# A change to a kernel

A Trainium2 kernel in Tile. Each change is traced through the code before it is run; then its result is given, and at the end why.

## The inputs

From the reference program:

~~~python
D_MODEL = 1024
BATCH = 1
SEQ = 512
DEPTH = 1
PLE_DIM = 256
MIX_WIDTH = D_MODEL
ATTN_WIDTH = MIX_WIDTH // 2
SGU_WIDTH = MIX_WIDTH - ATTN_WIDTH
HEAD_DIM = 64
N_ATTN_HEADS = ATTN_WIDTH // HEAD_DIM
N_SGU_GROUPS = 4
SGU_GROUP_DIM = SGU_WIDTH // N_SGU_GROUPS
SGU_CHUNK = 128
DILATION_PAIRS = ((128, 1), (512, 4), (2048, 16))
QBLK = 128
D_FF = ((8 * D_MODEL + 3 * 256 - 1) // (3 * 256)) * 256
PROJ_COLS = 3 * ATTN_WIDTH + 2 * SGU_WIDTH
EPS = 1e-6
NEG = -1e30
DEPTH_2 = 2
N_MIXERS = 2
N_A_LAYERS = (DEPTH_2 + 1) // 2
N_B_LAYERS = DEPTH_2 // 2
Q_BLOCK = 128
SB_HEADS = 16
SB_HEAD_DIM = D_MODEL // SB_HEADS
DSA_HEADS = 16
DSA_LATENT = 128
DSA_V_DIM = D_MODEL // DSA_HEADS
IDX_HEADS = 8
IDX_DIM = 64
TOPK_MAX = 256
DSA_IN = DSA_HEADS * DSA_LATENT + DSA_LATENT + IDX_HEADS * IDX_DIM + IDX_DIM + IDX_HEADS
NUM_BUCKETS = 32
MAX_DISTANCE = 128
FFN_DIM = 2816
CONV_W = 3
RMS_EPS = 1e-6
NEG_2 = -1e30
_drawn_inputs = setup_inputs
def setup_inputs(seed=0):
    out = dict(first_inputs(seed))
    for name, value in second_inputs(seed + 1).items():
        if name != "x":
            out[name + "_2"] = value
    return out
def setup_inputs(seed=0):
    import zlib
    import numpy as np
    out = dict(_drawn_inputs(seed))
    spreads = {}
    factors = {'sgu_ln_g': 3.478,
     'sgu_ln_b': 6.822,
     'b_pe_gate': 8.0,
     'ada_b_2': 6.372,
     'norm_mix_2': 6.356,
     'norm_ffn_2': 4.896,
     'dsa_q_norm_2': 8.0,
     'dsa_k_norm_2': 8.0,
     'rel_bias_2': 5.067,
     'ffn_conv_b_2': 8.0}
    for name, (base, spread) in spreads.items():
        noise = np.random.default_rng([zlib.crc32(name.encode()), seed]).standard_normal(out[name].shape)
        drawn = base * np.exp(spread * noise) if base else spread * noise
        out[name] = __import__('jax').numpy.asarray(drawn.astype(out[name].dtype))
    for name, factor in factors.items():
        out[name] = (out[name] * factor).astype(out[name].dtype)
    return out
~~~

## The kernel

This version passes the check below. Parts that the changes do not touch are left out, as marked.

~~~python
import itertools
import math
from contextlib import ExitStack
import concourse.bass as bass
import concourse.tile as tile
from concourse import mybir
F32 = mybir.dt.float32
F32R = mybir.dt.float32r
BF16 = mybir.dt.bfloat16
AF = mybir.ActivationFunctionType
ALU = mybir.AluOpType
PSUM = bass.MemoryType.PSUM
P = 128
S = 512
NB = S // P
D = 1024
KD = D // P
DFF = 2816
KF = DFF // P
EPS = 1e-6
NEG = -1e30
SENT = -3.0e38
TOPK = 128
AH, SBH, DH, IH = 8, 16, 16, 8
UNIT = 1024
BANKS = {"mm": 3, "sc": 2, "po": 1}
COLS = {}
# ... lines 28 to 37 left out
NCOLS = _n
def t5_buckets():
    out = []
    for n in range(S):
        if n < 16:
            out.append(n)
        else:
            v = 16 + int(math.log(n / 16) / math.log(128 / 16) * 16)
            out.append(min(v, 31))
    return out
class K:
    def __init__(self, tc, a, stop=99):
        self.tc, self.nc, self.a, self.stop = tc, tc.nc, a, stop
        self.n = 0
        self.turn = 0
        self.last = None
    def t(self, pool, shape, dt=F32, tag="t", bufs=None):
        self.n += 1
        return pool.tile(list(shape), dt, name=f"{tag}_{self.n}", tag=tag, bufs=bufs)
    def order(self, on):
        self.last = [] if on else None
    def queue(self, ins):
        if self.last is not None:
            for before in self.last:
                self.tc.add_manual_dep(ins.ins, before.ins.name,
                                       mybir.DependencyInfo(mybir.DependencyClass.NoSync, mybir.DependencyReason.DATA),
                                       reason="issue order")
            self.last = [ins]
    def matmul(self, *args, **kw):
        self.queue(self.nc.tensor.matmul(*args, **kw))
    def transpose(self, *args):
        self.queue(self.nc.tensor.transpose(*args))
    def unit(self, src, widths=(512, 512), eng=None):
        nc = self.nc
        n, raw = sum(widths), src
        if src is not self.first:
            raw = self.t(self.wp, [P, UNIT], F32, "raw", bufs=4)
            nc.sync.dma_start(raw[:, :n], src[:, :n])
        out, c = [], 0
        for w in widths:
            hi = self.t(self.wp, [P, 512], F32R, "whi", bufs=7)
            lo = self.t(self.wp, [P, 512], F32R, "wlo", bufs=7)
            nc.scalar.copy(hi[:, :w], raw[:, c:c + w])
            (eng or nc.vector).tensor_sub(lo[:, :w], raw[:, c:c + w], hi[:, :w].bitcast(F32))
            out.append((hi, lo))
            c += w
        return out
    def mm3(self, out, wh, wl, xh, xl, start, stop):
        mm = self.matmul
        mm(out, wl, xh, start=start, stop=False)
        mm(out, wh, xh, start=False, stop=False)
        mm(out, wh, xl, start=False, stop=stop)
# ... lines 90 to 104 left out
    def slabs(self, pss, parts, xs, m=P, per=4, ks=None, n=None):
        for _ in self.slab_steps(pss, parts, xs, m, per, ks, n):
            pass
    def slab_steps(self, pss, parts, xs, m=P, per=4, ks=None, n=None):
        n = n or len(xs)
        pause = False
        for k in range(n) if ks is None else ks:
            xh, xl = xs[k]
            s = slice(k % per * m, k % per * m + m)
            for ps, w in zip(pss, parts):
                if pause:
                    yield
                pause = True
                hi, lo = w[k // per]
                self.mm3(ps, hi[:, s], lo[:, s], xh, xl, k == 0, k == n - 1)
    def tokmajor(self, pss, srcs, xs):
        for _ in self.tok_steps(pss, srcs, xs):
            pass
    def tok_steps(self, pss, srcs, xs):
        w = []
        for k in range(KD):
            xh, xl = xs(k) if callable(xs) else xs[k]
            if k % 2 == 0:
                w = self.unit(srcs[k // 2])
            hi, lo = w[k % 2]
            for tb in range(NB):
                ts = slice(tb * P, (tb + 1) * P)
                self.mm3(pss[tb], xh[:, ts], xl[:, ts], hi, lo, k == 0, k == KD - 1)
                if (k, tb) != (KD - 1, NB - 1):
                    yield
    def bank(self, tag):
        return self.t(self.pp, [P, S], F32, tag, bufs=BANKS[tag])
    def any_ps(self):
        self.turn = (self.turn + 1) % 5
        return self.bank("sc" if self.turn > 2 else "mm")
    def mm_ps(self):
        return self.bank("mm")
    def sc_ps(self):
        return self.bank("sc")
    def tr_ps(self):
        return self.t(self.pp, [P, 2, S], F32, "tt", bufs=1)[:, 0, :]
    def four(self):
        return [self.bank("mm"), self.bank("mm"), self.bank("mm"), self.bank("po")]
    def add_square(self, acc, src, pool=None, tag="acc", eng=None):
        if acc is None:
            return self.square(src, self.t(pool or self.sp, [P, S], F32, tag, bufs=1))
        (eng or self.nc.gpsimd).tensor_add(acc, acc, self.square(src))
        return acc
    def square(self, src, out=None):
        sq = self.t(self.sp, [P, S], F32, "sq", bufs=2) if out is None else out
        self.nc.scalar.activation(sq, src, AF.Square)
        return sq
    def rsqrt(self, x, tag="rc", bufs=3, scale=1.0, pool=None):
# ... lines 158 to 160 left out
        nc.vector.tensor_single_scalar(i, x.bitcast(mybir.dt.int32), 1, op=ALU.logical_shift_right)
        nc.vector.tensor_scalar(i, i, -1.0, float(0x5F3759DF), op0=ALU.mult, op1=ALU.add)
        y = i.bitcast(F32)
        t = self.t(self.sp, [P, 16], F32, "rst", bufs=2)[:, :n]
        for k in range(3):
            z = self.t(pool or self.sp, [P, n], F32, tag, bufs=bufs) if k == 2 else y
            nc.vector.tensor_mul(t, y, y)
            nc.vector.scalar_tensor_tensor(t, t, -0.5, x, op0=ALU.mult, op1=ALU.mult)
            nc.vector.scalar_tensor_tensor(z, t, 1.5, y, op0=ALU.add, op1=ALU.mult)
        if scale != 1.0:
            nc.vector.tensor_scalar(z, z, scale, None, op0=ALU.mult)
        return z
    def stats(self, src, ones, out=None):
        rc = self.norm_cols(src, ones)
        return rc, self.norm_rows(rc, out)
    def norm_cols(self, src, ones):
        nc = self.nc
        pc = self.tr_ps()
        for tb in range(NB):
            self.matmul(pc[:, tb:tb + 1], src[:, tb * P:(tb + 1) * P], ones[:, 0:1], start=True, stop=True)
        ms = self.t(self.sp, [P, NB], F32, "ms", bufs=2)
        nc.vector.tensor_scalar(ms, pc[:, :NB], EPS, None, op0=ALU.add)
        rc = self.t(self.sp, [P, NB], F32, "rc", bufs=3)
        nc.gpsimd.tensor_tensor(rc, ms, self.mhalf[:, :NB], op=ALU.pow)
        return rc
    def norm_rows(self, rc, out=None):
# ... lines 187 to 193 left out
        if out == "bc":
            R = self.t(self.cp, [P, D], F32, "bc", bufs=1)[:, :S]
        else:
            R = self.t(self.sp, [P, S], F32, "R", bufs=1) if out is None else out
        nc.vector.tensor_copy(R, pb)
        return R
    def split(self, src, i, kind="h", pool=None):
        pool = pool or self.xp
        hi = self.t(pool, [P, S], F32R, f"{kind}h{i}", bufs=1)
        lo = self.t(pool, [P, S], F32R, f"{kind}l{i}", bufs=1)
        self.nc.scalar.copy(hi, src)
        self.nc.vector.tensor_sub(lo, src, hi.bitcast(F32))
        return hi, lo
    def split_scaled(self, src, col, i, kind="h", pool=None):
        pool = pool or self.xp
        tags = (f"hl{2 * i}", f"hl{2 * i + 1}") if kind == "hl" else (f"{kind}h{i}", f"{kind}l{i}")
        hi, lo = (self.t(pool, [P, S], F32R, tag, bufs=1) for tag in tags)
        self.x3 = self.nc.scalar.activation(hi, src, AF.Copy, scale=col)
        self.nc.vector.scalar_tensor_tensor(lo, src, col, hi.bitcast(F32), op0=ALU.mult, op1=ALU.subtract)
        return hi, lo
    def col(self, name, i=0):
        c = COLS[name] + i
        return self.consts[:, c:c + 1]
    def build(self):
        tc, nc, a = self.tc, self.nc, self.a
        with ExitStack() as ctx:
            cp = ctx.enter_context(tc.tile_pool(name="const", bufs=1))
            self.wp = ctx.enter_context(tc.tile_pool(name="w", bufs=1))
            self.xp = ctx.enter_context(tc.tile_pool(name="x", bufs=1))
            self.sp = ctx.enter_context(tc.tile_pool(name="small", bufs=1))
            self.dp = ctx.enter_context(tc.tile_pool(name="dram", bufs=1, space=bass.MemoryType.DRAM))
            self.pp = ctx.enter_context(tc.tile_pool(name="banks", bufs=1, space=PSUM))
            self.cp = cp
            X = [self.t(self.xp, [P, S], F32, f"X{k}") for k in range(KD)]
# ... lines 228 to 235 left out
            self.ident = self.t(cp, [P, P], F32, "ident")
            nc.gpsimd.memset(self.ident, 0.0)
            nc.gpsimd.affine_select(self.ident, self.ident, pattern=[[-1, P]], compare_op=ALU.not_equal,
                                    fill=1.0, base=0, channel_multiplier=1)
            self.ones1k = self.t(cp, [P, 1], F32, "ones1k")
# ... lines 241 to 249 left out
            self.ada = iter(())
            self.mod = [self.t(cp, [P, 48], F32, f"mod{l}") for l in range(2)]
            self.A = [self.t(cp, [P, KD], F32, f"A{b}") for b in range(4)]
            self.bsh = [self.t(cp, [P, 4], F32, f"bsh{b}") for b in range(4)]
            X, M, R = self.mixer_a(X, raw)
            if self.stop == 1:
                for k in range(KD):
                    self.post(X, M, R, k)
                return self.dump(X)
# ... lines 259 to 272 left out
    def dump(self, X):
        for k in range(KD):
            self.nc.sync.dma_start(self.a["out"][:, k], X[k])
    def mixer_a(self, X, raw):
        tc, nc, a = self.tc, self.nc, self.a
        xs = []
        def take(k):
            if k > 1:
                nc.sync.dma_start(X[k], a["x"][:, k])
            xs.append(self.split_scaled(X[k], self.col("ln_pre_mix", k), k))
            return xs[k]
        with ExitStack() as ctx:
            mp = ctx.enter_context(tc.tile_pool(name="mixa", bufs=1))
            gctx = ctx.enter_context(ExitStack())
            pm2 = gctx.enter_context(tc.tile_pool(name="gate", bufs=1))
# ... lines 288 to 290 left out
            row = self.t(self.cp, [P, D], F32, "bc", bufs=1)[:1]
            nc.gpsimd.dma_start(row, a["c"])
            silu = nc.scalar.activation(row, row, AF.Silu)
            self.tc.add_manual_dep(silu.ins, self.x3.ins.name, mybir.DependencyInfo(mybir.DependencyClass.NoSync, mybir.DependencyReason.DATA), reason="issue order")
            self.c_row = self.dp.tile([1, D], F32, name="c_row", tag="c_row")
            nc.gpsimd.dma_start(self.c_row, row)
            acc = None
            for k in range(KD):
                acc = self.add_square(acc, X[k])
            rc0, R0 = self.stats(acc, self.ones1k)
            pv = self.four()
            self.tokmajor(pv, [w0[8 + i] for i in range(4)], xs)
            V = []
# ... lines 304 to 308 left out
            nc.scalar.dma_start(wmT, a["wsT"])
            nc.gpsimd.affine_select(wmT, wmT, pattern=[[0, 4], [1, P]], compare_op=ALU.is_ge, fill=0.0,
                                    base=0, channel_multiplier=-1)
            bsr = self.t(pm2, [1, 512], F32, "bsr")
# ... lines 313 to 326 left out
            lnr = self.t(pm2, [P, 16], F32, "lnr")
            nc.vector.tensor_scalar(lnr, mv[:, :, 1], EPS, None, op0=ALU.add)
            lnr2 = self.rsqrt(lnr, "lnr2", 1, pool=pm2)
            pr = self.sc_ps()
# ... lines 331 to 334 left out
            RB = self.t(pm2, [P, 4, P], F32, "RB")
            nc.scalar.copy(RB, pr.rearrange("p (g i) -> p g i", g=4))
            for tb in range(NB):
                for g in range(4):
                    gs, c = slice(g * P, (g + 1) * P), tb * 4 + g
                    nc.vector.tensor_scalar(zt[tb][:, gs], zt[tb][:, gs], mv[:, c, 0:1], lnr2[:, c:c + 1],
                                            op0=ALU.subtract, op1=ALU.mult)
            sacc, ms = None, [None] * 8
            for g in range(4):
# ... lines 344 to 353 left out
                nc.vector.scalar_tensor_tensor(m.rearrange("p (b i) -> p b i", b=NB),
                                               pmx.rearrange("p (b i) -> p b i", b=NB), self.col("sgu_ln_g"),
                                               RB[:, g:g + 1, :].to_broadcast([P, NB, P]), op0=ALU.mult, op1=ALU.add)
                nc.vector.tensor_mul(u, u, m)
                ms[4 + g] = self.split_scaled(u, self.col("sgu_out_norm", g), 4 + g, "m", mp)
                sacc = self.add_square(sacc, u, mp, "sacc")
            dist, base = self.dilated_bias(pm2, mp)
            gctx.close()
            at = ctx.enter_context(tc.tile_pool(name="atta", bufs=1))
# ... lines 363 to 365 left out
            def project(i, j):
                ps = self.mm_ps()
                yield from self.slab_steps([ps], [self.unit(w0[12 + 2 * i + j])], xs)
                if j == 0:
                    self.stack_q(qs[i % 2], ps, -0.125, R0)
                else:
                    ks[i] = self.stack_k(at, ps, R0)
            bias = {}
            def block(h, qb):
                if qb == 0:
                    bias[h] = self.t(at, [P, S], F32, "Bt", bufs=1)
                    nc.vector.scalar_tensor_tensor(bias[h], dist, 2.0 ** (-8.0 * (h + 1.0) / AH), base, op0=ALU.mult, op1=ALU.add)
                L = (qb + 1) * P
                ps = self.sc_ps()
                self.stacked(ps, qs[h // 2 % 2], ks[h // 2], h % 2, qb)
                sb = self.t(at, [P, S], F32, "sb", bufs=2)
                nm = self.t(at, [P, 1], F32, "nm", bufs=3)
                nc.vector.tensor_tensor_reduce(sb[:, :L], ps[:, :L], bias[h][:, S - L:], scale=1.0,
                                               scalar=3.0e38, op0=ALU.add, op1=ALU.min, accum_out=nm)
                return self.softmax(at, sb, nm, L, -1.0)
            def av(i, A):
                o, tr, mul = self.av(at, A, lambda kb, h: V[kb][:, (2 * i + h) * 64:(2 * i + h + 1) * 64], nc.scalar.copy)
                def end():
                    if i < 2:
                        ms[i] = self.split_scaled(o, self.col("attn_out_norm", i), i, "m", mp)
                    else:
                        ms[i] = self.split_scaled(o, self.col("attn_out_norm", i), i, "hl")
                    aacc[0] = self.add_square(aacc[0], o)
                return tr, mul, end
            M, macc = [], None
# ... lines 396 to 426 left out
            for n in range(8):
# ... lines 428 to 434 left out
                nc.vector.tensor_add(M[n], M[n], m)
                macc = self.add_square(macc, M[n], eng=nc.vector if n == 7 else None)
                if n:
                    nc.scalar.mul(M[n - 1], M[n - 1], self.col("ln_post_mix", n - 1))
            nc.scalar.mul(M[7], M[7], self.col("ln_post_mix", 7))
        _, R = self.stats(macc, self.ones1k, out="bc")
        return X, M, R
    def attend(self, pairs, block, av, filler, budget, ahead=0):
        A = None
# ... lines 444 to 446 left out
        for i in range(-1, pairs):
# ... lines 448 to 463 left out
            A = nxt
# ... lines 465 to 467 left out
    def stack_q(self, out, src, scale, R=None):
        nc = self.nc
        if R is not None:
            f = self.t(self.sp, [P, S], F32, "sq", bufs=2)
            nc.vector.scalar_tensor_tensor(f, src, scale, R, op0=ALU.mult, op1=ALU.mult)
            src, scale = f, 1.0
        for h in range(2):
            hs, other = slice(h * 64, h * 64 + 64), slice(64 - h * 64, 128 - h * 64)
            nc.scalar.activation(out[hs, h, :], src[hs], AF.Copy, scale=scale)
            nc.vector.scalar_tensor_tensor(out[other, h, :], src[hs], scale, out[hs, h, :].bitcast(F32),
                                           op0=ALU.mult, op1=ALU.subtract)
    def stack_k(self, pool, src, R=None):
        nc = self.nc
# ... lines 481 to 485 left out
        for h in range(2):
            hs, other = slice(h * 64, h * 64 + 64), slice(64 - h * 64, 128 - h * 64)
            nc.scalar.copy(k[hs, h, 0, :], src[hs])
            nc.vector.tensor_sub(k[hs, h, 1, :], src[hs], k[hs, h, 0, :].bitcast(F32))
            nc.sync.dma_start(k[other, h].bitcast(F32), k[hs, h].bitcast(F32))
        return k
    def stacked(self, ps, q, k, h, qb, stop=True):
        n = max((qb + 1) * P, 256)
        for j in (1, 0):
            self.matmul(ps[:, :n], q[:, h, qb * P:(qb + 1) * P], k[:, h % k.shape[1], j, :n], start=j == 1, stop=stop and j == 0)
    def post(self, X, M, R, k):
        self.nc.vector.tensor_mul(M[k], M[k], R)
        self.nc.vector.tensor_add(X[k], X[k], M[k])
    def dilated_bias(self, pool, keep):
        nc = self.nc
        dist = self.t(keep, [P, S], F32, "dist")
        nc.gpsimd.iota(dist, pattern=[[-1, S]], base=S - P, channel_multiplier=1, allow_small_or_imprecise_dtypes=True)
        cnt = self.t(pool, [P, S], F32, "cnt")
        nc.vector.memset(cnt, 0.0)
        nc.vector.tensor_scalar(cnt, dist, 128.0, None, op0=ALU.is_le)
        for r in (4, 16):
            eq = self.t(pool, [P, S], F32, "eq", bufs=1)
            di = self.t(pool, [P, S], mybir.dt.int32, "di", bufs=1)
            nc.gpsimd.iota(di, pattern=[[-1, S]], base=S, channel_multiplier=1)
            nc.vector.tensor_single_scalar(di, di, r - 1, op=ALU.bitwise_and)
            nc.vector.tensor_copy(eq, di)
# ... lines 512 to 514 left out
        t2 = self.t(pool, [P, S], F32, "lt2")
        nc.vector.tensor_scalar(base, cnt, 0.0, 1e30, op0=ALU.is_equal, op1=ALU.mult)
        for c in (2, 3):
            nc.vector.tensor_scalar(t2, cnt, float(c), -math.log(c), op0=ALU.is_equal, op1=ALU.mult)
            nc.vector.tensor_add(base, base, t2)
        nc.gpsimd.affine_select(base, base, pattern=[[-1, S]], compare_op=ALU.is_ge, fill=1e30,
                                base=S - P, channel_multiplier=1)
        return dist, base
    def softmax(self, pool, sb, nm, L, sign):
        nc = self.nc
        e = self.t(pool, [P, L], F32, f"A{L}", bufs=4)
        den = self.t(pool, [P, 1], F32, "den", bufs=3)
        nc.scalar.activation(e, sb[:, :L], AF.Exp, bias=nm, scale=sign, accum_out=den)
        rd = self.t(pool, [P, 1], F32, "rd", bufs=2)
        nc.vector.reciprocal(rd, den)
        nc.vector.tensor_scalar(e, e, rd, None, op0=ALU.mult)
        return e
    def av(self, pool, A, V, copy):
        nc = self.nc
        out, at = self.bank("po"), {}
        def tr(kb):
            n = S - kb * P
            pt = self.t(self.pp, [P, 2, S], F32, "tt", bufs=1)
            for h in range(2):
                for qb in range(kb, NB):
                    self.transpose(pt[:, h, (qb - kb) * P:(qb - kb + 1) * P], A[h][qb][:, kb * P:(kb + 1) * P], self.ident)
            at[kb] = self.t(pool, [P, 2, S], F32, "AT", bufs=2)
            if copy is None:
                nc.vector.tensor_copy(at[kb][:, 0, :n], pt[:, 0, :n])
                nc.scalar.copy(at[kb][:, 1, :n], pt[:, 1, :n])
            else:
                copy(at[kb][:, :, :n], pt[:, :, :n])
        def mul(kb):
            for h in range(2):
                self.matmul(out[h * 64:h * 64 + 64, kb * P:], V(kb, h), at[kb][:, h, :S - kb * P], start=kb == 0, stop=kb == NB - 1)
        return out, tr, mul
    def ffn_a(self, X, M, R):
        tc, nc, a = self.tc, self.nc, self.a
        acc, xs = None, []
        with tc.tile_pool(name="ffn", bufs=1) as fp:
            ps = self.four()
            w = self.units([a["w_gate_up"][i] for i in range(4)])
            for k in range(KD):
                self.post(X, M, R, k)
                xs.append(self.split_scaled(X[k], self.col("ln_pre_ffn", k), k))
            self.slabs(ps, w, xs)
            for k in range(KD):
                acc = self.add_square(acc, X[k])
            _, R = self.stats(acc, self.ones1k)
            self.ada = (step for l in range(2) for step in self.ada_steps(l))
            hs = []
            for n in range(KF):
                if n > 1:
                    for j in range(2):
                        ps.append(self.any_ps())
                        self.slabs(ps[-1:], [self.unit(a["w_gate_up"][2 * n + j])], xs)
                        self.step()
                pg, pu = ps[:2]
                ps = ps[2:]
                g = self.t(fp, [P, S], F32, "g", bufs=2)
                nc.vector.tensor_mul(g, pg, R)
                nc.scalar.activation(g, g, AF.Silu)
                u = self.t(fp, [P, S], F32, "u", bufs=2)
                nc.vector.tensor_mul(u, pu, R)
                nc.gpsimd.tensor_mul(g, g, u)
                hs.append(self.split(g, n, "H", fp))
            es = []
            for k in range(2):
                e = self.t(self.sp, [P, S], F32, "sq", bufs=2)
                nc.scalar.dma_start(e, a["p"][:, k])
                hi = self.t(fp, [P, S], F32R, "g", bufs=2)
                lo = self.t(fp, [P, S], F32R, "u", bufs=2)
                nc.scalar.copy(hi, e)
                nc.vector.tensor_sub(lo, e, hi.bitcast(F32))
                es.append((hi, lo))
            M, macc = [], None
            for n in range(8):
                ps = self.down(a["w_down"][n], hs)
                macc = self.add_square(macc, ps, eng=nc.vector if n == 7 else None)
                M.append(self.t(self.xp, [P, S], F32, f"hh{n}", bufs=1))
                nc.scalar.mul(M[n], ps, self.col("ln_post_ffn", n))
                self.step(3 if n < 6 else n == 6)
            _, R = self.stats(macc, self.ones1k, out="psum")
            E = []
            for n in range(8):
                if n % 4 == 0:
                    w = self.unit(a["w_pe_proj"][n // 4], (512, 512))
                ps = self.bank("sc" if n % 2 else "mm")
                hi, lo = w[n % 4 // 2]
                c = n % 2 * 256
                self.slabs([ps], [[(hi[:, c:], lo[:, c:])]], es)
                e = self.t(fp, [P, S], F32, f"Hh{n}", bufs=1)
                nc.scalar.copy(e, ps)
                E.append(e)
            ps = self.four()
            w = self.units([a["w_pe_gate"][i] for i in range(4)])
            xs = []
            for k in range(KD):
                self.post(X, M, R, k)
                xs.append(self.split(X[k], 8 + k, "H", fp))
            if self.stop == 2:
                return "stop"
            self.begin()
            for n in range(8):
                if n == 0:
                    self.slabs(ps, w, xs)
                elif n > 3:
                    ps = [self.mm_ps()]
                    self.slabs(ps, [self.unit(a["w_pe_gate"][n])], xs)
                g = self.t(fp, [P, S], F32, "g", bufs=2)
                nc.scalar.activation(g, ps.pop(0), AF.Sigmoid, bias=self.col("b_pe_gate", n))
                nc.vector.tensor_mul(g, g, E[n])
                nc.vector.tensor_add(X[n], X[n], g)
                self.finish(X, n, 0)
                self.step(n < 6)
    def down(self, src, hs):
        ps = self.any_ps()
        w = self.unit(src[:, :1024]) + self.unit(src[:, 1024:2048]) + self.unit(src[:, 2048:], (512, 256))
        self.slabs([ps], [w], hs)
        return ps
    def broadcast_row(self, src):
        cb = self.t(self.cp, [P, D], F32, "bc", bufs=1)
        self.nc.sync.dma_start(cb, src)
        return cb
    def step(self, n=1):
        for _ in range(n):
            next(self.ada, None)
    def dots(self, jobs):
        nc, raw = self.nc, None
        for i, (src, row, out) in enumerate(jobs):
            raw = self.t(self.wp, [P, D], F32, "ada", bufs=1)
            nc.sync.dma_start(raw, src)
            yield
            self.tc.keep_in_program_order(
                nc.vector.tensor_tensor_reduce(raw, raw, row, scale=1.0, scalar=0.0, op0=ALU.mult, op1=ALU.add, accum_out=out))
    def ada_steps(self, l):
        nc, a = self.nc, self.a
        crow = bass.AP(tensor=self.c_row.tensor, offset=self.c_row.offset, ap=[[0, P], [1, D]])
        cb = self.broadcast_row(crow)
        mod = self.mod[l]
        c = COLS[f"ada_b{l}"]
        def columns(f0, f1):
            yield from self.dots([(a["ada_w"][l, f], cb, mod[:, f:f + 1]) for f in range(f0, f1)])
            nc.vector.tensor_add(mod[:, f0:f1], mod[:, f0:f1], self.consts[:, c + f0:c + f1])
        yield from columns(0, 40)
        for j, norm in enumerate(("norm_mix", "norm_ffn")):
            cn = COLS[f"{norm}{l}"]
            nc.vector.scalar_tensor_tensor(self.A[2 * l + j], mod[:, 24 * j + 8:24 * j + 16], 1.0, self.consts[:, cn:cn + KD],
                                           op0=ALU.add, op1=ALU.mult)
        for _ in range(3):
            yield
        pt = self.tr_ps()
        self.transpose(pt[:40, :P], mod[:, :40], self.ident)
        rows = self.t(self.sp, [P, S], F32, "sq", bufs=2)[:40, :P]
        nc.scalar.copy(rows, pt[:40, :P])
        flat = self.dp.tile([40, P], F32, name=f"mods{l}", tag=f"mods{l}")
        nc.sync.dma_start(flat, rows)
        for j in range(2):
            b = 2 * l + j
            sh = self.broadcast_row(bass.AP(tensor=flat.tensor, offset=flat.offset + 24 * j * P, ap=[[0, P], [1, D]]))
            yield from self.dots([(a["w_first"][b, i], sh, self.bsh[b][:, i:i + 1]) for i in range(4)])
        cb = self.broadcast_row(crow)
        yield from columns(40, 48)
    def begin(self):
        self.acc, self.xd = None, []
    def finish(self, X, n, b):
        self.xd.append(self.split_scaled(X[n], self.A[b][:, n:n + 1], n))
        self.acc = self.add_square(self.acc, X[n])
    def residual(self, X, n, ps, l, gate, b):
        self.nc.vector.scalar_tensor_tensor(X[n], ps, self.mod[l][:, gate * 8 + n:gate * 8 + n + 1], X[n],
                                            op0=ALU.mult, op1=ALU.add)
        if b < 4:
            self.finish(X, n, b)
        else:
            self.nc.sync.dma_start(self.a["out"][:, n], X[n])
    def enter(self, X, b, ws):
        nc = self.nc
        pss = [self.bank("mm"), self.bank("mm"), self.bank("sc"), self.bank("po")]
        w = self.units(ws)
        self.slabs(pss, w, self.xd, ks=range(0, 2))
        rc = self.norm_cols(self.acc, self.ones1k)
        self.slabs(pss, w, self.xd, ks=range(2, 3))
        R = self.norm_rows(rc)
        self.slabs(pss, w, self.xd, ks=range(3, KD))
        def slab(i, out=None, raw=False):
            u = self.t(self.sp, [P, S], F32, "sq", bufs=2) if out is None else out
            nc.vector.tensor_mul(u, pss[i], R)
            if raw:
                return u, self.bsh[b][:, i:i + 1]
            nc.scalar.activation(u, u, AF.Identity, bias=self.bsh[b][:, i:i + 1])
            return u
        mod, sh = self.mod[b // 2], 24 * (b % 2)
        def operand(pool, tag):
            xs = []
            for k in range(KD):
                hi = self.t(self.xp, [P, S], F32R, f"hh{k}", bufs=1)
                lo = self.t(self.xp, [P, S], F32R, f"hl{k}", bufs=1)
                f = self.t(pool, [P, S], F32, tag(k), bufs=1)
                (nc.gpsimd if k % 4 else nc.vector).tensor_mul(f, X[k], R)
                nc.vector.tensor_scalar(f, f, self.A[b][:, k:k + 1], mod[:, sh + k:sh + k + 1], op0=ALU.mult, op1=ALU.add)
                nc.scalar.copy(hi, f)
                nc.vector.tensor_sub(lo, f, hi.bitcast(F32))
                xs.append((hi, lo))
            return xs
        return slab, operand
    def project(self, X, src, ms, l, gate, b):
        state = {}
        def start(k):
            if not state:
                state.update(ps=[self.mm_ps() for _ in range(3)], w=self.units([src[i] for i in range(3)]), k=0)
            for j in range(state["k"], k):
                yield from self.slab_steps(state["ps"], state["w"], ms, ks=[j], n=KD)
                yield
            state["k"] = k
        def early():
            yield from start(KD - 2)
            state["ps"].append(self.sc_ps())
            state["w"].append(self.unit(src[3]))
            yield from self.slab_steps(state["ps"][3:], state["w"][3:], ms, ks=range(KD - 2), n=KD)
            yield
            yield from start(KD - 1)
        def rest():
            self.begin()
            ps, w = state["ps"], state["w"]
            self.slabs(ps, w, ms, ks=range(state["k"], KD))
            for n in range(KD):
                if not ps:
                    ps = [self.mm_ps()]
                    self.slabs(ps, [self.unit(src[n])], ms)
                self.residual(X, n, ps.pop(0), l, gate, b)
        return early, rest
    def mixer_sb(self, X):
        tc, nc, a = self.tc, self.nc, self.a
        with tc.tile_pool(name="sb", bufs=1) as mp:
            w = a["sb_w_in"]
            slab, operand = self.enter(X, 0, [w[8 + i] for i in range(4)])
            identb = self.t(mp, [P, P], BF16, "identb")
            nc.vector.tensor_copy(identb, self.ident)
            dmask = self.t(mp, [P, S], F32, "keep", bufs=2)[:, :P]
            nc.vector.memset(dmask, 0.0)
            nc.gpsimd.affine_select(dmask, dmask, pattern=[[-1, P]], compare_op=ALU.is_gt, fill=NEG, base=0, channel_multiplier=1)
            dmaskb = self.t(mp, [P, P], BF16, "dmaskb")
            nc.vector.tensor_copy(dmaskb, dmask)
            zero = self.t(mp, [P, 1], F32, "zero")
            nc.vector.memset(zero, 0.0)
            V = [self.t(mp, [P, 1024], F32, f"v{tb}") for tb in range(NB)]
            qs, ks = [self.t(mp, [P, 2, S], F32R, f"qs{b}") for b in range(2)], {}
            def take(i, j, src):
                if j == 0:
                    self.stack_q(qs[i % 2], src, 0.125)
                else:
                    ks[i] = self.stack_k(mp, src)
# ... lines 767 to 770 left out
            def values(half, pv):
                yield from self.tok_steps(pv, [w[4 * half + i] for i in range(4)], xs)
                for tb in range(NB):
                    nc.scalar.copy(V[tb][:, half * 512:(half + 1) * 512], pv[tb])
            ms = []
            def block(h, qb):
                L = (qb + 1) * P
# ... lines 778 to 784 left out
                nc.vector.tensor_tensor_scan(keep[:, :L][:, ::-1], keep[:, :L][:, ::-1], zero.to_broadcast([P, L]), 1.0,
                                             op0=ALU.mult, op1=ALU.add)
                nc.gpsimd.tensor_mul(beta[:, :L - 1], beta[:, :L - 1], keep[:, 1:L])
                return beta
            def av(i, A):
                o, tr, mul = self.av(mp, A, lambda kb, h: V[kb][:, (2 * i + h) * 64:(2 * i + h + 1) * 64], None if i == 7 else nc.vector.tensor_copy)
                def end():
                    if i < 6:
                        ms.append(self.split(o, i, "m", mp))
                        return
                    m = self.t(mp, [P, 2, 2, S], F32R, "k", bufs=2)
                    nc.scalar.copy(m[:, 0, 0, :], o)
                    nc.vector.tensor_sub(m[:, 0, 1, :], o, m[:, 0, 0, :].bitcast(F32))
                    ms.append((m[:, 0, 0, :], m[:, 0, 1, :]))
                return tr, mul, end
            def filler():
                tt = self.t(self.pp, [P, 2, S], F32, "tt", bufs=1)
                yield from values(1, [tt[:, 0, :], tt[:, 1, :], self.bank("po"), self.mm_ps()])
                yield
                for i in range(2, 8):
                    for j in (1, 0):
                        pq = self.mm_ps()
                        yield from self.slab_steps([pq], [self.unit(w[8 + 2 * i + j])], xs)
                        take(i, j, pq)
                        yield
                yield from early()
            for _ in values(0, [self.mm_ps(), self.mm_ps(), self.mm_ps(), self.sc_ps()]):
                pass
            early, rest = self.project(X, a["sb_w_out"], ms, 0, 2, 1)
            self.attend(SBH // 2, block, av, filler(), (38, 18, 15, 19, 14, 17, 11, 10, 12))
            rest()
    def ffn_conv(self, X, l):
        tc, nc, a = self.tc, self.nc, self.a
        with tc.tile_pool(name="ffn", bufs=1) as fp:
            w = a["ffn_w_up"][l]
            cc = self.t(fp, [P, 4, 44], F32, "conv")
            nc.sync.dma_start(cc, a["conv"][l])
            slab, operand = self.enter(X, 2 * l + 1, [w[i] for i in range(4)])
            xs = operand(fp, lambda k: f"Hh{14 + k}")
            hs = []
            for n in range(KF):
                ys = []
                for j in range(2):
                    if n < 2:
                        ps = slab(2 * n + j)
                    else:
                        ps = self.any_ps()
                        self.slabs([ps], [self.unit(w[2 * n + j])], xs)
                        self.step(n > 3)
                    f = j * KF + n
                    y = self.t(fp, [P, S], F32, "gu"[j], bufs=2)
                    tap = [cc[:, t, f:f + 1] for t in range(3)]
                    nc.scalar.activation(y, ps, AF.Identity, bias=cc[:, 3, f:f + 1], scale=tap[2])
                    for d in (1, 2):
                        nc.vector.scalar_tensor_tensor(y[:, d:], ps[:, :S - d], tap[2 - d], y[:, d:], op0=ALU.mult, op1=ALU.add)
                    ys.append(y)
                g, u = ys
                nc.scalar.activation(g, g, AF.Silu)
                nc.gpsimd.tensor_mul(g, g, u)
                hs.append(self.split(g, n, "H", fp))
            self.begin()
            for n in range(8):
                ps = self.down(a["ffn_w_down"][l, n], hs)
                self.step(2)
                self.residual(X, n, ps, l, 5, 2 * l + 2)
    def mixer_dsa(self, X):
        tc, nc, a = self.tc, self.nc, self.a
        with ExitStack() as ctx:
            Tw = self.Tw
            mp = ctx.enter_context(tc.tile_pool(name="dsa", bufs=1))
            w = a["dsa_w_in"]
            slab, operand = self.enter(X, 2, [w[i] for i in range(4)])
            xs = operand(mp, lambda k: f"q{8 + k}")
            lat = slab(0, self.t(mp, [P, S], F32, "q13"))
            def index_query(i, u, bias):
                q = self.t(mp, [P, 2, S], F32R, f"v{i}")
                for h in range(2):
                    hs, other = slice(h * 64, h * 64 + 64), slice(64 - h * 64, 128 - h * 64)
                    nc.scalar.activation(q[hs, h, :], u[hs], AF.Identity, bias=bias[hs])
                    nc.vector.scalar_tensor_tensor(q[other, h, :], u[hs], bias[hs], q[hs, h, :].bitcast(F32),
                                                   op0=ALU.add, op1=ALU.subtract)
                return q
            qi = [index_query(i, *slab(1 + i, raw=True)) for i in range(3)]
            pq = self.mm_ps()
            self.slabs([pq], [self.unit(w[4])], xs)
            q = self.t(mp, [P, 2, S], F32R, "v3")
            self.stack_q(q, pq, 1.0)
            qi.append(q)
            pk = self.mm_ps()
            self.slabs([pk[:72]], [self.unit(w[5], (288, 288))], xs, m=72)
            ki = self.t(mp, [P, 1, 2, S], F32R, "AT", bufs=2)
            for h in range(2):
                hs = slice(h * 64, h * 64 + 64)
                nc.scalar.copy(ki[hs, 0, 0, :], pk[0:64])
                if h == 0:
                    nc.vector.tensor_sub(ki[hs, 0, 1, :], pk[0:64], ki[hs, 0, 0, :].bitcast(F32))
                else:
                    nc.scalar.copy(ki[hs, 0, 1, :], ki[0:64, 0, 1, :].bitcast(F32))
            wiT = self.t(mp, [P, S], F32, "Th", bufs=2)[:IH]
            nc.scalar.mul(wiT, pk[64:72], IH ** -0.5)
            pw = self.tr_ps()
            for qb in range(NB):
                self.transpose(pw[:, qb * IH:(qb + 1) * IH], wiT[:, qb * P:(qb + 1) * P], self.ident[:IH, :IH])
            wi = self.t(mp, [P, NB, IH], F32, "wi")
            nc.vector.tensor_copy(wi, pw[:, :NB * IH].rearrange("p (b h) -> p b h", b=NB))
            work, left = [None] * NB, {}
            def index(qb, h):
                L = (qb + 1) * P
                if h == 0:
# ... lines 894 to 899 left out
                if h == 0:
                    nc.vector.tensor_scalar(isc[:, :L], r[:, :L], wi[:, qb, 0:1], None, op0=ALU.mult)
                else:
                    nc.vector.scalar_tensor_tensor(isc[:, :L], r[:, :L], wi[:, qb, h:h + 1], isc[:, :L],
                                                   op0=ALU.mult, op1=ALU.add)
                if h == IH - 1:
                    nc.gpsimd.affine_select(isc[:, L - P:L], isc[:, L - P:L], pattern=[[-1, P]], compare_op=ALU.is_ge,
                                            fill=NEG, base=0, channel_multiplier=1)
                    left[qb] = TOPK // 8
            def rounds(n):
                for _ in range(n):
                    if not left:
                        return
                    qb = max(left, key=lambda q: left[q] * (q + 3))
                    left[qb] -= 1
                    if not left[qb]:
                        del left[qb]
                    L = (qb + 1) * P
                    m8 = self.t(mp, [P, 8], F32, "m8", bufs=8)
                    nc.vector.max(m8, work[qb][:, :L])
                    nc.vector.match_replace(work[qb][:, :L], m8, work[qb][:, :L], SENT)
# ... lines 921 to 923 left out
            def query(h):
                pq = self.mm_ps()
                yield from self.slab_steps([pq], [self.unit(w[6 + h], eng=nc.gpsimd)], xs)
                q = self.t(mp, [P, S], F32, f"q{h}")
                nc.scalar.copy(q, pq)
                Q.append(q)
            def norms(h, n=4):
                rows = self.t(self.sp, [P, S], F32, "R", bufs=1)
                for j in range(n):
# ... lines 933 to 935 left out
                    self.matmul(pn[js], ones32, sq, start=True, stop=True)
                    nc.scalar.copy(rows[js], pn[js])
                yield
                yield
# ... lines 940 to 942 left out
                ms_ = self.t(mp, [P, NB, n], F32, f"qms{n}", bufs=2)
                nc.vector.tensor_scalar(ms_, pt.rearrange("p (b j r) -> p b j r", b=NB, j=4)[:, :, :n, 0], EPS, None, op0=ALU.add)
                r_ = self.rsqrt(ms_.rearrange("p b j -> p (b j)"), f"rq{h}", 1, 128.0 ** -0.5, mp)
                neg = self.t(mp, [P, NB * n], F32, f"rn{h}")
                nc.vector.tensor_scalar(neg, r_, -1.0, None, op0=ALU.mult)
                inv = self.t(mp, [P, NB * n], F32, f"ri{h}")
                nc.vector.reciprocal(inv, r_)
                for j in range(n):
                    rq.append([x.rearrange("p (b j) -> p b j", b=NB)[:, :, j] for x in (r_, neg, inv)])
            V = []
            def ahead():
# ... lines 954 to 969 left out
                kn.append(self.t(mp, [P, S], F32, "kn"))
                nc.vector.scalar_tensor_tensor(kn[0], lat, gg, Rk, op0=ALU.mult, op1=ALU.mult)
                for tb in range(NB):
                    V.append(self.t(mp, [P, 1024], F32, f"v{tb}"))
                for half in range(2):
                    for tb in range(NB):
                        ts = slice(tb * P, (tb + 1) * P)
                        ps = self.mm_ps()
                        self.mm3(ps, lh[:, ts], ll[:, ts], wu[half][0], wu[half][1], True, True)
                        nc.scalar.copy(V[tb][:, half * 512:(half + 1) * 512], ps)
                        yield
                        next(norm, None)
# ... lines 982 to 989 left out
            ll = self.t(mp, [P, S], F32R, "q15")
            nc.scalar.copy(lh, lat)
            nc.vector.tensor_sub(ll, lat, lh.bitcast(F32))
            kn, steps = [], ahead()
# ... lines 994 to 1010 left out
            for qb in range(NB):
                L = (qb + 1) * P
# ... lines 1013 to 1015 left out
                else:
                    pk_ = work[qb]
                    nc.vector.tensor_scalar(pk_[:, :L], work[qb][:, :L], SENT, NEG, op0=ALU.not_equal, op1=ALU.mult)
                nc.gpsimd.affine_select(pk_[:, L - P:L], pk_[:, L - P:L], pattern=[[-1, P]], compare_op=ALU.is_ge,
                                        fill=NEG, base=0, channel_multiplier=1)
                pick[qb] = pk_
            ms = []
            def biases():
                for h in range(DH):
                    th = self.t(mp, [P, S], F32, "Th", bufs=2)
                    nc.sync.dma_start(th, bass.AP(tensor=Tw.tensor, offset=Tw.offset + h * 1024, ap=[[1, P], [1, S]]))
                    for qb in range(NB):
                        L = (qb + 1) * P
                        bm = self.t(mp, [P, S], F32, "sb", bufs=4)
                        nc.scalar.activation(bm[:, :L], th[:, :L][:, ::-1], AF.Copy, scale=rq[h][2][:, qb:qb + 1])
                        nc.gpsimd.tensor_add(bm[:, :L], bm[:, :L], pick[qb][:, :L])
                        yield bm
            bias = biases()
            bms = [next(bias) for _ in range(2)]
            def block(h, qb):
                L = (qb + 1) * P
                ps = self.sc_ps()
                self.matmul(ps[:, :L], Q[h][:, qb * P:(qb + 1) * P], kn[:, :L], start=True, stop=True)
                r, neg, inv = (x[:, qb:qb + 1] for x in rq[h])
                bm = bms.pop(0)
                nm = self.t(mp, [P, 1], F32, "nm", bufs=4)
                nc.vector.tensor_tensor_reduce(bm[:, :L], ps[:, :L], bm[:, :L], scale=1.0, scalar=SENT,
                                               op0=ALU.add, op1=ALU.max, accum_out=nm)
                nc.vector.tensor_scalar(nm, nm, neg, None, op0=ALU.mult)
                bms.extend(itertools.islice(bias, 1))
                return self.softmax(mp, bm, nm, L, r)
            def av(i, A):
                o, tr, mul = self.av(mp, A, lambda kb, h: V[kb][:, (2 * i + h) * 64:(2 * i + h + 1) * 64], nc.scalar.copy)
                def end():
                    hi = self.t(mp, [P, S], F32R, f"q{2 * i}")
                    lo = self.t(mp, [P, S], F32R, f"q{2 * i + 1}")
                    nc.scalar.copy(hi, o)
                    nc.vector.tensor_sub(lo, o, hi.bitcast(F32))
                    ms.append((hi, lo))
                return tr, mul, end
            def filler():
                norm = iter(())
                for h in range(10, 16):
                    for _ in query(h):
                        yield
                        next(norm, None)
                    yield
                    if h in (11, 13, 15):
                        norm = norms(h, 4 if h == 11 else 2)
                for _ in early():
                    yield
                    next(norm, None)
# ... lines 1068 to 1070 left out
    def rel_bias(self, pool):
        nc, a = self.nc, self.a
        rb = self.t(self.cp, [DH, 32], F32, "rb")
        nc.gpsimd.dma_start(rb, a["rel_bias"])
        row = self.t(pool, [P, 2, S], F32, "AT", bufs=2).rearrange("p a b -> p (a b)")[:DH]
        b = t5_buckets()
# ... lines 1077 to 1083 left out
        for v, x0, x1 in runs:
            nc.gpsimd.tensor_copy(row[:, x0:x1], rb[:, v:v + 1].to_broadcast([DH, x1 - x0]))
        self.Tw = self.dp.tile([DH, 1024], F32, name="Tw", tag="Tw")
        nc.gpsimd.dma_start(self.Tw, row)
def lay_out(i):
    import numpy as np
    def c(x):
        return np.ascontiguousarray(x)
    def fm(w):
        k, n = w.shape
        return c(w.reshape(k // P, P, n // P, P).transpose(2, 1, 0, 3).reshape(n // P, P, k))
    def tm(w):
        m = w.shape[1] // 512
        return c(w.reshape(4, 2, P, m, 512).transpose(3, 0, 2, 1, 4).reshape(4 * m, P, 1024))
    def pairs(a, b):
        return c(np.stack([fm(a), fm(b)], 1).reshape(-1, P, a.shape[0]))
    def cols(v):
        return v.reshape(-1, P).T
    i = {k: np.asarray(v) for k, v in i.items()}
    o = {}
    o["x"] = c(i["x"][0].T.reshape(KD, P, S).transpose(1, 0, 2))
    o["p"] = c(i["p"][0, 0].T.reshape(2, P, S).transpose(1, 0, 2))
    w = i["w_in"][0]
# ... lines 1107 to 1119 left out
    w = i["dsa_w_in_2"][0]
    last = w[:, 2688:2760].reshape(KD, P, 72).transpose(1, 0, 2).reshape(1, P, 576)
    last = np.concatenate([last, np.zeros((1, P, 448), np.float32)], 2)
    o["dsa_w_in"] = c(np.concatenate([fm(w[:, 2048:2176]), fm(w[:, 2176:2688]), last, fm(w[:, :2048])]))
# ... lines 1124 to 1148 left out
def kernel(_stop=99, **inputs):
# ... lines 1150 to 1154 left out
    for name, v in lay_out(inputs).items():
        arrays[f"in_{name}"] = v
        args[name] = nc.dram_tensor(f"in_{name}", v.shape, mybir.dt.from_np(v.dtype), kind="ExternalInput").ap()
    args["out"] = nc.dram_tensor("out_x", (P, KD, S), F32, kind="ExternalOutput").ap()
# ... lines 1159 to 1164 left out
~~~

## The check

Each version is built for the chip and then run in the instruction-level simulator with its race detector on. The run must end, and the outputs must be finite and agree with the reference within bounds. A version can fail by a data race, a semaphore race, a deadlock, NaN or inf, wrong values, a read of memory that it has not written, or a refusal by the build. The simulator fills memory that was never written with NaN and refuses most reads of bytes that still belong to an earlier tile. Tile gives a tile its slot at its first write; tiles of one tag take their slots in the order in which the code first writes them, while other ready work may be reordered; a deadlock over slots is found when the kernel is built.

## Change 1, to the kernel above

~~~diff
--- before.py
+++ after.py
@@ -593,7 +593,7 @@
                 macc = self.add_square(macc, ps, eng=nc.vector if n == 7 else None)
                 M.append(self.t(self.xp, [P, S], F32, f"hh{n}", bufs=1))
                 nc.scalar.mul(M[n], ps, self.col("ln_post_ffn", n))
-                self.step(3 if n < 6 else n == 6)
+                self.step(3 if n < 7 else 0)
             _, R = self.stats(macc, self.ones1k, out="psum")
             E = []
             for n in range(8):
@@ -626,7 +626,6 @@
                 nc.vector.tensor_mul(g, g, E[n])
                 nc.vector.tensor_add(X[n], X[n], g)
                 self.finish(X, n, 0)
-                self.step(n < 6)
     def down(self, src, hs):
         ps = self.any_ps()
         w = self.unit(src[:, :1024]) + self.unit(src[:, 1024:2048]) + self.unit(src[:, 2048:], (512, 256))
@@ -679,7 +678,7 @@
         self.acc, self.xd = None, []
     def finish(self, X, n, b):
         self.xd.append(self.split_scaled(X[n], self.A[b][:, n:n + 1], n))
-        self.acc = self.add_square(self.acc, X[n])
+        self.acc = self.add_square(self.acc, X[n], eng=self.nc.vector if n == KD - 1 else None)
     def residual(self, X, n, ps, l, gate, b):
         self.nc.vector.scalar_tensor_tensor(X[n], ps, self.mod[l][:, gate * 8 + n:gate * 8 + n + 1], X[n],
                                             op0=ALU.mult, op1=ALU.add)
@@ -710,10 +709,10 @@
                 hi = self.t(self.xp, [P, S], F32R, f"hh{k}", bufs=1)
                 lo = self.t(self.xp, [P, S], F32R, f"hl{k}", bufs=1)
                 f = self.t(pool, [P, S], F32, tag(k), bufs=1)
-                (nc.gpsimd if k % 4 else nc.vector).tensor_mul(f, X[k], R)
-                nc.vector.tensor_scalar(f, f, self.A[b][:, k:k + 1], mod[:, sh + k:sh + k + 1], op0=ALU.mult, op1=ALU.add)
-                nc.scalar.copy(hi, f)
-                nc.vector.tensor_sub(lo, f, hi.bitcast(F32))
+                shift = mod[:, sh + k:sh + k + 1]
+                nc.vector.scalar_tensor_tensor(f, X[k], self.A[b][:, k:k + 1], R, op0=ALU.mult, op1=ALU.mult)
+                nc.scalar.activation(hi, f, AF.Identity, bias=shift)
+                nc.vector.scalar_tensor_tensor(lo, f, shift, hi.bitcast(F32), op0=ALU.add, op1=ALU.subtract)
                 xs.append((hi, lo))
             return xs
         return slab, operand
@@ -845,7 +844,7 @@
             self.begin()
             for n in range(8):
                 ps = self.down(a["ffn_w_down"][l, n], hs)
-                self.step(2)
+                self.step(3)
                 self.residual(X, n, ps, l, 5, 2 * l + 2)
     def mixer_dsa(self, X):
         tc, nc, a = self.tc, self.nc, self.a
~~~

### Trace

1. The hunks, in order.
 - `ffn_a` down loop: `self.step(...)` becomes 3 calls for n = 0..6 and 0 for n = 7. It moves the `ada` generator, with tags `ada`, `bc`, `tt`, `sq` and tiles `mod`, `A`, `bsh`.
 - `ffn_a` gate loop: `self.step(n < 6)` is removed.
 - `finish`: the last add into `acc` goes to the Vector engine at n = 7.
 - `operand`: `f = X*A*R`. The shift `mod[:, sh+k]` moves into a ScalarE bias and a Vector scalar. Tags `hh{k}`, `hl{k}` and the `f` tag are the same.
 - `ffn_conv` down loop: 3 calls per n instead of 2.

2. Generator length, counted in calls of `next`. One layer of `ada_steps` yields 40 (`columns(0, 40)`) + 3 + 8 (two groups of four `dots`) + 8 (`columns(40, 48)`) = 59. Each `dots` job yields after its DMA, so its reduce is traced by the next call. For layer 0:
 - call 41 finishes the 40th dot, the bias add, `A[0]` and `A[1]`;
 - call 44 traces the `tt` transpose and `mods0`;
 - call 48 finishes `bsh[0]`;
 - call 52 finishes `bsh[1]`;
 - call 60 finishes `mod[0][:, 40:48]` and, inside the same call, starts layer 1 with its first yield.

 Layer 1's k-th yield is call 59 + k. `A[2]` and `A[3]` therefore come in call 100, the transpose in 103, `bsh[2]` in 107, `bsh[3]` in 111, and the end in call 119.

3. Calls in `ffn_a`. The `n > 1` branch runs n = 2..21, two j each: 40 calls. The old down loop adds 6*3 + 1 = 19, giving 59, and the gate loop adds 6, giving 65. The new down loop adds 7*3 = 21, giving 61, and nothing follows. Does anything in the gate loop read a tile not yet traced? `self.finish(X, n, 0)` reads `A[0]`, traced at call 41, in the first trip of the down loop. That read is covered.

4. What does `mixer_sb` need with only 61 calls made? `enter(X, 0, ...)` reads `bsh[0]` (call 48), `operand` reads `mod[0][:, 0:8]` (41), the residual uses gate 2, columns 16..23 (41), and `finish` with b = 1 reads `A[1]` (41). All lie below 61. Parts of `mixer_sb` and `attend` are left out; if they step the generator, the count only grows.

5. Does `ffn_conv` with l = 0 still get its values? `enter(X, 1, ...)` reads `bsh[1]` (52) and `mod[0][:, 24:32]` (41). The down loop reads gate 5, columns 40..47 of `mod[0]`, added in call 60. With 61 calls made, that is one call of margin, and call 60 falls in the n = 6 trip of `ffn_a` (calls 59, 60, 61). Had that trip kept its single step, the count would have ended at 59.

6. The tightest point is `finish(X, 0, 2)` inside `residual` for n = 0, which reads `self.A[2][:, 0:1]`. Steps in the loop over n: `self.step(n > 3)` is in the `else`, so n = 4..21, twice, is 36 calls; 61 + 36 = 97. At down n = 0, `self.step(3)` stands before `self.residual`, making 98, 99, 100. Is call 100 the one that writes `A[2]`? Layer 1 yields number 40 at call 99, leaving dot 40 pending. Call 100 traces that reduce, then the `tensor_add` on `mod[1][:, 0:40]`, then both `scalar_tensor_tensor` writes to `A[2]` and `A[3]`, and stops at the first of the three bare yields. The write is traced before the read, and Tile derives the RAW wait. With the old 2 calls it would have been 99, one short, so the third call is needed. The old code had 65 + 36 + 2 = 103.

7. The rest of that loop: n = 1 reaches 103, n = 2 reaches 106, n = 3 reaches 109 and n = 7 reaches 97 + 24 = 121. `bsh[2]` (107) and `bsh[3]` (111) are ready before `mixer_dsa`. The end is call 119; calls 120 and 121 return through `next(self.ada, None)`. Gate 5 of layer 1 is complete too.

8. Slots around the moved calls. Layer 1's transpose takes `tt` (bufs=1) in down n = 1 instead of n = 0. `down` holds one `mm` or `sc` bank there, not `tt`; the transpose's inputs come from Vector reduces fed by DMA, none waiting on the held bank. `rows` takes an `sq` slot and is read by one DMA; `finish` then takes the other or waits for that DMA. No cycle forms. In `ffn_a`, call 44 still falls in down n = 1 (43 after n = 0), well before `stats(..., out="psum")`. The inside of `norm_rows` is partly left out; whichever bank it returns, no call between that point and the last `post` uses `tt`.

9. Tags `bc` and `ada`, one slot each. At call 60, `columns(40, 48)` has traced its last read of `cb` before the new `broadcast_row(crow)` writes. Call 61 traces the dot on `raw` before the next DMA into `ada`. After it, one loaded `raw` and one `cb` stay live over `mixer_sb`. The old code also left a live `cb` and `raw` there, at call 65 of the same 40-dot run, so the space is unchanged. After call 119 nothing is pending, so fewer tiles cross `mixer_dsa`.

10. `finish` on the Vector engine at n = 7: `acc` is an SBUF fp32 [128, 512] tile, last written by a GpSimd add at n = 6; `square` gives an SBUF `sq`. Vector waits on the GpSimd add through Tile's tracking of `acc`. The reader `norm_cols(self.acc, ...)` follows later. `self.acc` is not None at n = 7, so the `eng` branch is reached. Both inputs start at partition 0.

11. `operand` algebra. Old: (X*R)*A + shift. New: f = (X*A)*R, hi = round(f + shift), lo = (f + shift) - hi. They are the same apart from rounding order. Does hi round the value that lo subtracts from? ScalarE forms f*1 + bias in fp32; Vector forms f + shift in fp32, then subtracts `hi.bitcast(F32)`. Any difference in hi is absorbed by lo, since lo is taken against the stored hi.

12. Legality of the new operands. `X[k]`, `R` and `f` are SBUF: `norm_rows` with `out=None` copies into a `sp` tile. `A[b][:, k:k+1]` and `shift` are [128, 1] fp32. `AF.Identity` with a per-partition bias and F32R output is the form `index_query` uses. Two tensor inputs and the scalar all start in quadrant 0, so the Vector hang the Trainium skill describes in its VectorE page for inputs in different quadrants has no instance.

13. Lifetimes in `operand`. `f` is first written by Vector, then read by ScalarE and Vector; hi is first written by ScalarE after f, lo by Vector after hi, the same order as before. `hh{k}` and `hl{k}` held `self.xd`, whose last reader is `self.slabs(..., ks=range(3, KD))`, traced earlier. Is `f` read afterwards as the shifted value? Only `(hi, lo)` is appended, and `lat` makes its own tile under `q13` after `operand` returns. The unshifted `f` leaks nowhere in the printed lines.

14. Weighing. No fault was met. The riskiest new access is the read of `A[2]` at down n = 0 of `ffn_conv` with l = 0, closed by `self.step(3)` bringing the count to exactly 100 before `self.residual`. Next is `mod[0][:, 40:48]`, closed at call 60 of 61. The forecast is that the version passes.

Verdict before the run: it passes the check (chance of passing: 93 in 100).

### Result

The version passed the check. It also gave the right result on a Trainium2 chip.

## Why change 1 passed

A near version read memory that it had not written, or went out of bounds:

~~~text
RuntimeError: Attempt to read data for sbuf tensor A2_21_106 (id: 26) accessed memory that's uninitialized
~~~

From that version to this one:

~~~diff
--- before.py
+++ after.py
@@ -594,5 +594,5 @@
                 M.append(self.t(self.xp, [P, S], F32, f"hh{n}", bufs=1))
                 nc.scalar.mul(M[n], ps, self.col("ln_post_ffn", n))
-                self.step(3 if n < 6 else n == 6)
+                self.step(3 if n < 7 else 0)
             _, R = self.stats(macc, self.ones1k, out="psum")
             E = []
@@ -845,5 +845,5 @@
             for n in range(8):
                 ps = self.down(a["ffn_w_down"][l, n], hs)
-                self.step(3 if n < 7 else 1)
+                self.step(3)
                 self.residual(X, n, ps, l, 5, 2 * l + 2)
     def mixer_dsa(self, X):
~~~

`ffn_conv` with `l = 0` reads the tile `A[2]` early: in the down loop at n = 0, `self.residual(X, n, ps, l, 5, 2 * l + 2)` reaches `finish` with b = 2, whose `split_scaled` takes `self.A[b][:, n:n + 1]`. `A[2]` is written only when the generator `ada` reaches layer 1's two `scalar_tensor_tensor` writes. By the yields of `ada_steps`, layer 0 yields 59 times and layer 1 yields 40 more before them, so the write comes in call 100.

This version makes 40 calls in the gate/up loop of `ffn_a`, 21 from `self.step(3 if n < 7 else 0)`, 36 from `self.step(n > 3)` and 3 from `self.step(3)` ahead of the residual. That is exactly 100, so the write is traced before the read.

The near version had `self.step(3 if n < 6 else n == 6)`, which gives 19, so it stood at 40 + 19 + 36 + 3 = 98. The write then came in the n = 1 trip, after the n = 0 read. Its message names `A2_21_106` as uninitialized, which fits the tag `A{b}` with b = 2. Its other differing line changes only the n = 7 trip. The rule, that a tile read before its write in trace order holds nothing, comes from the message and the check; the counts come from the code.

The trace in hindsight. The forecast was right. Step 6 decided it: 61 + 36 = 97, then 100 at the read, against a write in call 100. The near run supports this count, since 98 fails on the same tile.

Step 5 is false in "With 61 calls made, that is one call of margin": gate 5 is read in the down loop of `ffn_conv`, when 100 calls have been made, 40 beyond call 60. Step 14 repeats it with "closed at call 60 of 61". The safety conclusion stands.

Step 4 allowed for steps in left-out parts of `mixer_sb` and `attend`; the near failure means at most one such call can precede the read. The pass settles the doubts about the new `operand`, the Vector add in `finish` and the moved `tt` use, in the simulator and for the result on the chip.

To carry over. When a change moves or drops calls that advance a generator which writes tiles, count the calls made before each first read of such a tile and compare with the call that writes it, at the earliest reading trip and not only at the loop's end.
